# A change to a kernel

A Trainium2 kernel in Tile for eight cores. Each change is traced through the code before it is run; then its result is given, and at the end why.

## The inputs

From the reference program:

~~~python
D_MODEL = 2048
BATCH = 1
SEQ = 256
DEPTH = 2
CHUNK = 64
Q_BLOCK = 128
EPS = 1e-6
N_BRANCH = 3
BRANCH_WIDTH = D_MODEL // 2
A_NOPE = 128
A_ROPE = 64
A_V = 128
A_HEADS = BRANCH_WIDTH // A_V
A_Q_RANK = D_MODEL // 4
A_KV_RANK = D_MODEL // 8
A_ROPE_THETA = 10000.0
B_DK = 64
B_DV = 128
B_HEADS = BRANCH_WIDTH // B_DV
B_ROT = B_DK // 4
B_ROPE_THETA = 500000.0
C_DH = 128
C_HEADS = BRANCH_WIDTH // C_DH
C_LEFT_CHUNKS = 8
C_BAND = (C_LEFT_CHUNKS + 1) * CHUNK
C_REL_MAX = 128
C_N_REL = (CHUNK - 1) + C_REL_MAX + 1
IN_SPLITS = (A_Q_RANK, A_KV_RANK, A_ROPE, BRANCH_WIDTH,
             B_HEADS * 2 * B_DK, B_HEADS * 2 * B_DK, B_HEADS * B_DV, BRANCH_WIDTH,
             C_HEADS * C_DH, C_HEADS * C_DH, C_HEADS * C_DH, BRANCH_WIDTH,
             N_BRANCH * D_MODEL)
D_IN = sum(IN_SPLITS)
SPLIT_POINTS = tuple(int(v) for v in np.cumsum(IN_SPLITS)[:-1])
kernel_name = "hybrid_mla_diff_chunkband_block"
_drawn_inputs = setup_float32
def setup_float32(seed: int = 0) -> dict:
    key = jax.random.key(0)
    ks = jax.random.split(key, 18)
    def nrm(k, shape, scale):
        return jax.random.normal(k, shape, jnp.float32) * scale
    def gain(k, shape):
        return 1.0 + 0.02 * jax.random.normal(k, shape, jnp.float32)
    return {
        "x": nrm(ks[0], (BATCH, SEQ, D_MODEL), 1.0),
        "g_pre": gain(ks[1], (DEPTH, D_MODEL)),
        "w_in": nrm(ks[2], (DEPTH, D_MODEL, D_IN), D_MODEL ** -0.5),
        "a_g_cq": gain(ks[3], (DEPTH, A_Q_RANK)),
        "a_g_ckv": gain(ks[4], (DEPTH, A_KV_RANK)),
        "a_w_uq": nrm(ks[5], (DEPTH, A_Q_RANK, A_HEADS * (A_NOPE + A_ROPE)), A_Q_RANK ** -0.5),
        "a_w_ukv": nrm(ks[6], (DEPTH, A_KV_RANK, A_HEADS * (A_NOPE + A_V)), A_KV_RANK ** -0.5),
        "a_g_q": gain(ks[7], (DEPTH, A_NOPE + A_ROPE)),
        "a_g_k": gain(ks[8], (DEPTH, A_NOPE + A_ROPE)),
        "b_g_q": gain(ks[9], (DEPTH, B_DK)),
        "b_g_k": gain(ks[10], (DEPTH, B_DK)),
        "b_lam": nrm(ks[11], (DEPTH, 4, B_DK), 0.1),
        "b_g_sub": gain(ks[12], (DEPTH, B_DV)),
        "c_g_q": gain(ks[13], (DEPTH, C_DH)),
        "c_g_k": gain(ks[14], (DEPTH, C_DH)),
        "c_rel_bias": nrm(ks[15], (DEPTH, C_HEADS, C_N_REL), 0.2),
        "w_branch": nrm(ks[16], (DEPTH, N_BRANCH, BRANCH_WIDTH, D_MODEL), BRANCH_WIDTH ** -0.5),
        "w_out": nrm(ks[17], (DEPTH, D_MODEL, D_MODEL), D_MODEL ** -0.5),
    }
def setup_float32(seed=0):
    import zlib
    import numpy as np
    out = dict(_drawn_inputs(seed))
    spreads = {}
    factors = {'g_pre': 3.761,
     'a_g_cq': 8.0,
     'a_g_ckv': 8.0,
     'a_g_q': 8.0,
     'a_g_k': 8.0,
     'b_g_q': 7.198,
     'b_g_k': 6.957,
     'b_g_sub': 8.0,
     'c_g_q': 8.0,
     'c_g_k': 8.0,
     'c_rel_bias': 4.613}
    for name, (base, spread) in spreads.items():
        noise = np.random.default_rng([zlib.crc32(name.encode()), seed]).standard_normal(out[name].shape)
        drawn = base * np.exp(spread * noise) if base else spread * noise
        out[name] = jnp.asarray(drawn.astype(out[name].dtype))
    for name, factor in factors.items():
        out[name] = (out[name] * factor).astype(out[name].dtype)
    return out
def setup_inputs():
    return {k: jnp.asarray(v).astype(jnp.bfloat16) for k, v in setup_float32(0).items()}
~~~

## The kernel

This version passes the check below. Parts that the changes do not touch are left out, as marked.

~~~python
import math
import ml_dtypes
import numpy as np
import concourse.bass as bass
from concourse import mybir
BF = mybir.dt.bfloat16
F32 = mybir.dt.float32
FR = mybir.dt.float32r
F16 = mybir.dt.float16
I32 = mybir.dt.int32
ALU = mybir.AluOpType
ACTF = mybir.ActivationFunctionType
AX = mybir.AxisListType
EPS = 1e-6
NEG = -1e30
GROUPS = [list(range(8))]
def input_shard_spec():
    ax8 = ("core_a", "core_b", "hbm")
    return {
        "a_w_uq": (None, None, ax8),
        "a_w_ukv": (None, None, ax8),
        "c_rel_bias": (None, ("core_a", "core_b"), None),
        "w_branch": (None, None, None, ax8),
        "w_out": (None, None, ax8),
    }
def _rope_table(dim, theta):
    inv = (1.0 / (np.float32(theta) ** (np.arange(0, dim, 2, dtype=np.float32) / dim))).astype(np.float32)
    ang = np.arange(256, dtype=np.float32)[None, :] * inv[:, None]
    return np.cos(ang), np.sin(ang)
# ... lines 30 to 32 left out
    tb = np.zeros((2, 128, 256), np.float32)
    cb, sb = _rope_table(16, 500000.0)
# ... lines 35 to 81 left out
def kernel(tc, ins, outs):
    nc = tc.nc
    out = outs[0]
    V, S, T, G, SP = nc.vector, nc.scalar, nc.tensor, nc.gpsimd, nc.sync
    mm = T.matmul
    def mmx(*a, **k):
        return T.matmul(*a, skip_group_check=True, **k)
    tfn, tbn, cfn, ccn = _constants()
# ... lines 90 to 93 left out
    rel_d = nc.dram_tensor("rel_ext", [4, 384], BF)
    with tc.sbuf_pool(name="const", bufs=1) as cp, tc.sbuf_pool(name="wts", bufs=1) as wp, \
            tc.sbuf_pool(name="work", bufs=1) as kp, tc.psum_pool(name="ps", bufs=1) as pp:
        def acc(name):
            return pp.tile([128, 512], F32, name=name, tag="acc", bufs=4)
        def sm(name):
            return pp.tile([128, 512], F32, name=name, tag="sm", bufs=4)
        def wk(shape, dt, tag, bufs, name=None):
            return kp.tile(shape, dt, name=name or tag, tag=tag, bufs=bufs)
# ... lines 103 to 106 left out
        ccb = cp.tile([128, 1664], BF, name="ccb")
        SP.dma_start(out=ccb[:, 0:128], in_=cc_d[:, 0:128])
        for c in range(2):
            t = cp.tile([128, 2, 1024], BF, name=f"xn{c}", tag=f"xn{c}")
# ... lines 111 to 113 left out
        gp = cp.tile([128, 128], BF, name="gp")
        V.memset(gp[:], 0.0)
        SP.dma_start(out=gp[0:32, :], in_=ins["g_pre"].rearrange("l (k p) -> (l k) p", p=128))
        tabs = cp.tile([4, 192], BF, name="tabs")
        SP.dma_start(out=tabs[:], in_=ins["c_rel_bias"].rearrange("l h n -> (l h) n"))
        vec = cp.tile([128, 128], BF, name="vec")
        V.memset(vec[:], 0.0)
        R_V = 12
        names = [("aq", "a_g_q", 0, 128), ("aqr", "a_g_q", 128, 64), ("ak", "a_g_k", 0, 128), ("akr", "a_g_k", 128, 64), ("bq", "b_g_q", 0, 64),
                 ("bk", "b_g_k", 0, 64), ("bs", "b_g_sub", 0, 128), ("cq", "c_g_q", 0, 128), ("ck", "c_g_k", 0, 128)]
        rows = {nm: R_V + 2 * i for i, (nm, _, _, _) in enumerate(names)}
        def load_param(eng, nm, src, so, ln):
            d = vec[rows[nm]:rows[nm] + 2, :]
            v_ = ins[src][:, so:so + ln]
            if nm in ("aqr", "akr"):
                eng.dma_start(out=d.rearrange("o (a b) -> o a b", b=16)[:, :, 0:8], in_=v_.rearrange("o (a b) -> o a b", b=8))
            elif nm in ("bq", "bk"):
                eng.dma_start(out=d.rearrange("o (a b) -> o a b", b=64), in_=v_.unsqueeze(1).to_broadcast([2, 2, 64]))
            else:
                eng.dma_start(out=d, in_=v_)
        for a_ in names[4:]:
            load_param(SP, *a_)
        ext = cp.tile([4, 384], BF, name="ext")
# ... lines 137 to 139 left out
        SP.dma_start(out=rel_d[:, :], in_=ext[:])
        pid = SP.partition_id()
# ... lines 142 to 147 left out
        selq, selk = ccb[:, 1280:1408], ccb[:, 1408:1536]
        rotA = ccb[:, 384:512]
        w_in = ins["w_in"]
        W = [{}, {}]
        wvs = [w_in[l].rearrange("(k p) n -> p k n", p=128) for l in range(2)]
        def load_l(l):
            d, wv = W[l], wvs[l]
            t = wp.tile([128, 16, 128], BF, name="wL")
            G.memset(t[:, :, 104:128], 0.0)
            SP.dma_start(out=t[:, :, 0:64], in_=wv[:, :, bass.ds(pid * 64, 64)])
            SP.dma_start(out=t[:, :, 64:96], in_=wv[:, :, bass.ds(pid * 32 + 512, 32)])
            SP.dma_start(out=t[:, :, 96:104], in_=wv[:, :, bass.ds(pid * 8 + 768, 8)])
            d["L"] = [t]
        def load_qk(l):
            d, wv = W[l], wvs[l]
            d["Q"], d["K"] = [], []
            for c in range(4):
                ks = slice(c * 4, c * 4 + 4)
                for nm, s in (("Q", 0), ("K", 1)):
                    t = wp.tile([128, 4, 256], BF, name=f"w{nm}{c}")
                    SP.dma_start(out=t[:], in_=wv[:, ks, bass.ds(bc_off + (1856 + 1024 * s), 256)])
                    d[nm].append(t)
        def load_vz(l):
            d, wv = W[l], wvs[l]
            d["V"], d["Z"] = [], []
            for nm, s in (("V", 2), ("Z", 3)):
                for c in range(2):
                    t = wp.tile([128, 8, 256], BF, name=f"w{nm}{c}")
                    SP.dma_start(out=t[:], in_=wv[:, c * 8:c * 8 + 8, bass.ds(bc_off + (1856 + 1024 * s), 256)])
                    d[nm].append(t)
            t = wp.tile([128, 16, 128], BF, name="wAZ")
            SP.dma_start(out=t[:], in_=wv[:, :, bass.ds(pid * 128 + 832, 128)])
            d["AZ"] = t
        def load_u(l):
            d = W[l]
            t = wp.tile([128, 4, 256], BF, name="wUQ")
            V.memset(t[:, :, 128:256], 0.0)
            tr = wp.tile([128, 4, 192], BF, name="wUQr")
            for t_ in range(4):
                SP.dma_start(out=tr[:, t_, :], in_=ins["a_w_uq"][l].rearrange("(r t p) n -> t r p n", r=8, t=4)[t_])
            V.tensor_copy(t[:, :, 0:128], tr[:, :, 0:128])
            for t_ in range(4):
                V.tensor_copy(t[:, t_, 128:256].rearrange("p (a b) -> p a b", b=16)[:, :, 0:8], tr[:, t_, 128:192].rearrange("p (a b) -> p a b", b=8))
            d["UQ"] = t
            t = wp.tile([128, 2, 256], BF, name="wUKV")
            for t_ in range(2):
                SP.dma_start(out=t[:, t_, :], in_=ins["a_w_ukv"][l].rearrange("(r t p) n -> t r p n", r=8, t=2)[t_])
            d["UKV"] = t
        def gate_load(l):
            for nm, tg in (("wG0", "wG0"), ("wG1", "wG1")):
                t = wp.tile([128, 16, 256], BF, name=nm + "n", tag=tg)
                V.tensor_copy(t[:, 0, 0:1], stG[:, 0, 0:1])
                load_g(l, (int(nm[2]),), t)
            load_o(l)
        def load_g(l, ns, t=None):
            d, wv = W[l], wvs[l]
            d.setdefault("G", {})
            for n in ns:
                if t is None or n != ns[0]:
                    t = wp.tile([128, 16, 256], BF, name=f"wG{n}", tag=f"wG{n % 2}")
                for c in range(2):
                    SP.dma_start(out=t[:, c * 8:c * 8 + 8], in_=wv[:, c * 8:c * 8 + 8, bass.ds(pid * 256 + (10048 + 2048 * n), 256)])
                d["G"][n] = t
        def load_o(l):
            d = W[l]
            d["BR"] = [None] * 3
            for n in (1, 2, 0):
                t = wp.tile([128, 8, 256], BF, name=f"wB{n}")
                SP.dma_start(out=t[:], in_=ins["w_branch"][l, n].rearrange("(k p) n -> p k n", p=128))
                d["BR"][n] = t
            d["O"] = []
            for c in range(2):
                t = wp.tile([128, 8, 256], BF, name=f"wO{c}")
                SP.dma_start(out=t[:], in_=ins["w_out"][l].rearrange("(r c p) n -> p c r n", c=2, p=128)[:, c])
                d["O"].append(t)
        load_l(0)
        load_qk(0)
        hk = rel_d[0:1, :]
        hb = wk([128, 4, 256], BF, "hb", 1)
        SP.dma_start(out=hb[:], in_=bass.AP(tensor=hk.tensor, offset=0, ap=[[1, 128], [384, 4], [1, 256]]))
# ... lines 228 to 236 left out
        for a_ in names[0:4]:
            load_param(G, *a_)
        G.dma_start(out=ccb[:, 128:1664], in_=cc_d[:, 128:1664])
        tff = cp.tile([128, 528], F32, name="tff")
        G.dma_start(out=tff[:], in_=tf_d[bass.ds(gpar, 1), :, :].rearrange("o p n -> p (o n)"))
        tbb = cp.tile([128, 256], BF, name="tbb")
# ... lines 243 to 245 left out
        cff = cp.tile([128, 640], F32, name="cff")
# ... lines 247 to 251 left out
        cosb, sinb = tff[:, 0:256], tff[:, 256:512]
        flagB, flagC = tff[:, 512:513], tff[:, 513:514]
        m01 = [tff[:, 514:515], tff[:, 515:516]]
        alpha, qsc = tff[:, 516:517], tff[:, 517:518]
        R_V = 12
        ones1 = cp.tile([128, 1], BF, name="ones1")
        V.memset(ones1[:], 1.0)
        epst = cp.tile([128, 1], F32, name="epst")
        V.memset(epst[:], EPS)
        onet = cp.tile([128, 1], F32, name="onet")
        V.memset(onet[:], 1.0)
        xg = [cp.tile([128, 8, 256], F16, name=f"xg{c}") for c in range(2)]
        xlo = [cp.tile([128, 8, 256], F16, name=f"xlo{c}", tag=f"exA{c}") for c in range(2)]
        stG = cp.tile([128, 8, 2], F32, name="stG")
        gpre = cp.tile([128, 32], F32, name="gpre")
# ... lines 267 to 269 left out
        stat0 = cp.tile([128, 2, 4], F32, name="stat0")
        def xstat(c, tb):
            junk = wk([128, 512], BF, "t1", 6)
            S.activation(junk[:], xn[c][:, tb, :], ACTF.Square, accum_out=stat0[:, tb, c:c + 1])
        for tb in range(2):
            xstat(0, tb)
        scv = cp.tile([128, 2], F32, name="scv")
        sci = cp.tile([128, 2], I32, name="sci")
# ... lines 278 to 280 left out
        scf = cp.tile([128, 2], I32, name="scf")
        V.tensor_scalar(scf[:], sci[:], 23, None, op0=ALU.logical_shift_left)
        sct = scf[:].bitcast(F32)
        dS = cp.tile([128, 2, 128], BF, name="dS")
        for tb in range(2):
# ... lines 286 to 302 left out
        with tc.issue_after(last_v.ins), tc.issue_after(last_t.ins):
            onesF = cp.tile([128, 128], FR, name="onesF")
            V.memset(onesF[:].bitcast(F32), 1.0)
            o128 = cp.tile([128, 128], FR, name="o128")
            V.memset(o128[:].bitcast(F32), 1.0 / 128)
            onesbcF = cp.tile([128, 128], FR, name="onesbcF")
            V.tensor_copy(onesbcF[:], onesbc)
            ones64F = cp.tile([128, 128], FR, name="ones64F")
            V.tensor_copy(ones64F[:], ccb[:, 256:384])
            selS = cp.tile([128, 128], FR, name="selS")
            V.tensor_copy(selS[:], ccb[:, 1536:1664])
            ones_b = cp.tile([128, 128], BF, name="ones_b")
            V.memset(ones_b[:], 1.0)
            scB = cp.tile([128, 256], F32, name="scB")
# ... lines 317 to 320 left out
            sc2 = cp.tile([128, 2], F32, name="sc2")
            V.tensor_tensor(sc2[:], sct, sct, op=ALU.mult)
            gv = cp.tile([128, 64], F32, name="gv")
# ... lines 324 to 326 left out
            def gcol(nm, l):
                r = rows[nm] + l
                return gv[:, r:r + 1]
            xr = cp.tile([128, 2, 256], F32, name="xr0")
# ... lines 331 to 335 left out
            xrg = cp.tile([128, 2, 256], F32, name="xrg")
            for cb in range(2):
                V.scalar_tensor_tensor(xrg[:, cb, :], xr[:, cb, :], gv[:, 30 + cb:31 + cb], scB[:], op0=ALU.mult, op1=ALU.mult)
            Fb = cp.tile([128, 4, 256], BF, name="Fb")
# ... lines 340 to 345 left out
            ls = cp.tile([128, 4], F32, name="ls")
            V.reduce_sum(ls[:], lp[:], axis=AX.X)
            le = cp.tile([128, 4], F32, name="le")
# ... lines 349 to 351 left out
            for l in range(2):
                cf_ = cp.tile([128, 2], F32, name=f"coef{l}")
                V.memset(cf_[:, 0:1], 1.0)
                d = cp.tile([128, 1], F32, name=f"lamd{l}")
# ... lines 356 to 359 left out
                gg = cp.tile([128, 8], F32, name=f"gg{l}")
                tmp = cp.tile([128, 4], F32, name=f"ggt{l}")
# ... lines 362 to 373 left out
                gl_ = cp.tile([128, 1], F32, name=f"glat{l}")
# ... lines 375 to 377 left out
            def layer_tables(l):
                k, gg = lyr[l], lyr[l]["gg"]
                for nm, sc, base in (("q", gg[:, 0:1], cosb), ("k", gg[:, 1:2], cosb), ("aq", gg[:, 6:7], cff[:, 128:384]), ("ak", gcol("akr", l), cff[:, 128:384])):
                    t = cp.tile([128, 256], F32, name=f"ct{nm}{l}", tag=f"ct{nm}")
                    V.tensor_scalar(t[:], base, sc, None, op0=ALU.mult)
                    k["c" + nm] = t
                for nm, sc, base in (("q", gg[:, 0:1], rotT), ("k", gg[:, 1:2], rotT), ("aq", gg[:, 6:7], rotA), ("ak", gcol("akr", l), rotA)):
                    t = cp.tile([128, 128], FR, name=f"rt{nm}{l}", tag=f"rt{nm}")
                    V.tensor_scalar(t[:], base, sc, None, op0=ALU.mult)
                    k["r" + nm] = t
            layer_tables(0)
        def bc2(ap, n=2):
            return ap.unsqueeze(1).to_broadcast([128, n, 256])
        def v2(t, n=256):
            return t.rearrange("p (a b) -> p a b", b=n)
        yG = [cp.tile([128, 8, 256], F16, name=f"yG{c}", tag=f"xn{c}") for c in range(2)]
        gB = [cp.tile([128, 8, 256], F16, name=f"gB{c}", tag=f"exA{c}") for c in range(2)]
        gA = cp.tile([128, 8, 256], F16, name="gA")
        stsum = cp.tile([128, 2], F32, name="stsum0")
        V.reduce_sum(stsum[:], stat0[:], axis=AX.X)
        for l in range(2):
            w, k = W[l], lyr[l]
            korder = [(r, cb) for r in range(8) for cb in range(2)] if l == 0 else [(r, cb) for cb in range(2) for r in range(8)]
            def xk(r, cb):
                return xg[cb][:, r, :]
            def wc(lst, r, cb):
                kb = 2 * r + cb
                per = 16 // len(lst)
                return lst[kb // per][:, kb % per]
            pair = l == 0
            def split(src, tag, p=slice(0, 128), n=512, dt=F16, eng=None):
                hi = wk([128, n], dt, tag + "h", 1)
                S.copy(hi[p, :], src)
                lo = wk([128, n], dt, {"qA": "q0l", "kA": "q1l"}.get(tag, tag + "l"), 1)
                V.tensor_tensor(lo[p, :], src, hi[p, :], op=ALU.subtract)
                return [hi, lo]
            def terms(a, b):
                return [(a[0], b[0])] + ([(a[0], b[1]), (a[1], b[0])] if pair else [])
# ... lines 416 to 418 left out
            for i, (r, cb) in enumerate(korder):
                for m_, xx in enumerate(xs_):
                    mm(psL[:, 0:256], w["L"][0][:, 2 * r + cb, :], xx[cb][:, r, :], start=i == 0 and m_ == 0, stop=i == 15 and m_ == np_ - 1)
# ... lines 422 to 431 left out
            latG = [cp.tile([128, 7, 256], ldt, name=f"latG{l}{i}", tag=f"latG{i}") for i in range(np_)]
            with tc.collective(replica_groups=GROUPS, shared_outs=[t[:] for t in latG], sems=np_) as cc:
                ninc = [cc.remote_dma_broadcast_einops(latG[i][:], lsnd[i][0:112, :], remote_sem=cc.sems[i], repeat="R (t p) f -> S (R p) t f", sizes={"t": 7, "p": 16}) for i in range(np_)]
                for i in range(np_):
                    cc.wait_inc(cc.sems[i], ninc[i], acquire=[latG[i][:]])
            for i, (r, cb) in enumerate(korder):
                for m_, xx in enumerate(xs_):
                    f, e = i == 0 and m_ == 0, i == 15 and m_ == np_ - 1
                    for p_, lst in ((psQ, w["Q"]), (psK, w["K"])):
                        for j in range(2):
                            mmx(p_[:, j * 256:j * 256 + 256], wc(lst, r, cb)[:, j * 128:j * 128 + 128], xx[cb][:, r, :], start=f and j == 0, stop=e)
# ... lines 443 to 463 left out
            def qknorm(psq, ct, rt, which):
                u = wk([128, 512], FR, "u", 2)
                S.copy(u[:], psq[:])
                sq = wk([128, 512], FR, "sq", 2)
                S.activation(sq[:], psq[:], ACTF.Square)
                pss = sm("pss")
                mm(pss[:], onesbcF[:], sq[:], start=True, stop=True)
                psr = sm("psr")
                mm(psr[:], rt[:], u[:], start=True, stop=True)
                v = wk([128, 512], F32, "fv", 2)
                V.tensor_tensor(v2(v[:]), v2(pss[:]), bc2(epsxB), op=ALU.add)
                S.activation(v[:], v[:], ACTF.Ln)
                S.activation(v[:], v[:], ACTF.Exp, scale=-0.5)
                t1 = wk([128, 512], F32, "ft", 2)
                V.tensor_tensor(v2(t1[:]), v2(psq[:]), bc2(ct[:]), op=ALU.mult)
                t2 = wk([128, 512], F32, "ft2", 1)
                V.tensor_tensor(v2(t2[:]), v2(psr[:]), bc2(sinb), op=ALU.mult)
                V.tensor_tensor(t1[:], t1[:], t2[:], op=ALU.add)
                if which == "k":
                    if pair:
                        V.tensor_tensor(t1[:], t1[:], v[:], op=ALU.mult)
                        return split(t1[:], "kt")
                    kt = wk([128, 512], F16, "kth", 1)
                    V.tensor_tensor(kt[:], t1[:], v[:], op=ALU.mult)
                    return [kt]
                res = []
                if pair:
                    V.tensor_tensor(t1[:], t1[:], v[:], op=ALU.mult)
                for i in range(2):
                    q = wk([128, 512], F16, f"q{i}h", 1)
                    if pair:
                        S.activation(q[:], t1[:], ACTF.Copy, scale=m01[i])
                        ql = wk([128, 512], F16, f"q{i}l", 1)
                        V.scalar_tensor_tensor(ql[:], t1[:], m01[i], q[:], op0=ALU.mult, op1=ALU.subtract)
                        res.append([q, ql])
                    else:
                        V.scalar_tensor_tensor(q[:], t1[:], m01[i], v[:], op0=ALU.mult, op1=ALU.mult)
                        res.append([q])
                return res
            qT = qknorm(psQ, k["cq"], k["rq"], "q")
            kT = qknorm(psK, k["ck"], k["rk"], "k")
            psV = acc("psV")
# ... lines 506 to 509 left out
            for tb in range(2):
                V.tensor_scalar(vt[:, tb, :], psV[:, tb * 256:tb * 256 + 256], st4[:, tb:tb + 1], None, op0=ALU.mult)
            psm = sm("psm")
            for i in range(np_):
                mm(psm[:, 0:256], selq, latG[i][:, 6, :], start=i == 0, stop=i == np_ - 1)
            for i in range(np_):
                mm(psm[:, 256:512], selk, latG[i][:, 6, :], start=i == 0, stop=i == np_ - 1)
            epl = wk([128, 512], F32, "epl", 1)
            V.scalar_tensor_tensor(v2(epl[:]), v2(psm[:]), EPS, bc2(epsxE[:]), op0=ALU.mult, op1=ALU.add)
            psk2 = sm("psk2")
            for tb in range(2):
                for i in range(np_):
                    mm(psk2[:, tb:tb + 1], latG[i][:, 6, tb * 128:tb * 128 + 128], selk[:, 0:1], start=i == 0, stop=i == np_ - 1)
            skv = wk([128, 2], F32, "skv", 1)
            V.tensor_tensor(skv[:], psk2[:, 0:2], st4[:, 2:4], op=ALU.add)
            S.activation(skv[:], skv[:], ACTF.Ln)
            S.activation(skv[:], skv[:], ACTF.Exp, scale=-0.5)
            psva = sm("psva")
            for tb in range(2):
                for m_ in range(2 * np_):
                    i, t_ = m_ // 2, m_ % 2
                    mm(psva[:, tb * 128:tb * 128 + 128], latG[i][:, 4 + t_, tb * 128:tb * 128 + 128], w["UKV"][:, t_, 128:256], start=m_ == 0, stop=m_ == 2 * np_ - 1)
            va = wk([128, 2, 128], F16, "va", 1)
            for tb in range(2):
                V.tensor_scalar(va[:, tb, :], psva[:, tb * 128:tb * 128 + 128], skv[:, tb:tb + 1], None, op0=ALU.mult)
            psq = sm("psq")
            for h_ in range(2):
                for m_ in range(4 * np_):
                    i, t_ = m_ // 4, m_ % 4
                    mm(psq[:, h_ * 256:h_ * 256 + 256], w["UQ"][:, t_, h_ * 128:h_ * 128 + 128], latG[i][:, t_, :], start=m_ == 0, stop=m_ == 4 * np_ - 1)
            psk = sm("psk")
            for m_ in range(2 * np_):
                i, t_ = m_ // 2, m_ % 2
                mm(psk[:, 0:256], w["UKV"][:, t_, 0:128], latG[i][:, 4 + t_, :], start=m_ == 0, stop=m_ == 2 * np_ - 1)
            krf = wk([128, 256], FR, "t1", 6)
            if pair:
                krs = wk([128, 256], F32, "t1", 6)
                V.tensor_tensor(krs[:], latG[0][:, 6, :], latG[1][:, 6, :], op=ALU.add)
                V.tensor_copy(krf[:], krs[:])
                krs = krs[:]
            else:
                V.tensor_copy(krf[:], latG[0][:, 6, :])
                krs = latG[0][:, 6, :]
            def anorm(psn, rope_src, ro, rope_f, gn, ct, rt, epsr, tag):
                sq = wk([128, 512], FR, "sq", 2)
                S.activation(sq[:, 0:256], psn, ACTF.Square)
                S.activation(sq[:, 256:512], rope_src, ACTF.Square)
                pss = sm("pss")
                mm(pss[:, 0:256], o128[:], sq[:, 0:256], start=True, stop=True)
                mm(pss[:, 256:512], ones64F[:], sq[:, 256:512], start=True, stop=True)
                psr = sm("psr")
                mm(psr[:, 0:256], rt[:], rope_f, start=True, stop=True)
                v = wk([128, 512], F32, "fv", 2)
                V.tensor_tensor(v[:, 0:256], pss[:, 0:256], epsr[0], op=ALU.add)
                V.tensor_tensor(v[:, 256:512], pss[:, 256:512], epsr[1], op=ALU.add)
                S.activation(v[:], v[:], ACTF.Ln)
                S.activation(v[:], v[:], ACTF.Exp, scale=-0.5)
                t1 = wk([128, 512], F32, "ft", 2)
                V.tensor_tensor(t1[:, 256:512], rope_src, ct[:], op=ALU.mult)
                t2 = wk([128, 512], F32, "ft2", 1)
                V.tensor_tensor(t2[:, 0:256], psr[:, 0:256], sinA, op=ALU.mult)
                V.tensor_tensor(t1[:, 256:512], t1[:, 256:512], t2[:, 0:256], op=ALU.add)
                o = t1 if pair else wk([128, 512], F16, tag + "h", 1)
                V.scalar_tensor_tensor(o[:, 0:256], psn, gn, v[:, 0:256], op0=ALU.mult, op1=ALU.mult)
                V.tensor_tensor(o[:, 256:512], t1[:, 256:512], v[:, 256:512], op=ALU.mult)
                return split(o[:], tag) if pair else [o]
            sinA = cff[:, 384:640]
            ur = wk([128, 512], FR, "u", 2)
            S.copy(ur[:, 0:256], psq[:, 256:512])
            qA = anorm(psq[:, 0:256], psq[:, 256:512], None, ur[:, 0:256], k["gaq"], k["caq"], k["raq"], (epl[:, 0:256], epl[:, 0:256]), "qA")
            kA = anorm(psk[:, 0:256], krs, None, krf[:], k["gak"], k["cak"], k["rak"], (epl[:, 256:512], epsxB), "kA")
            def sigm(ps_, n, dst):
                z = wk([128, 512], F32, "ft", 2)
                V.tensor_tensor(v2(z[:, 0:n * 256]), v2(ps_[:, 0:n * 256]), bc2(rstdB, n), op=ALU.mult)
                zc = wk([128, 512], F32, "fzc", 2)
                V.tensor_scalar(zc[:, 0:n * 256], z[:, 0:n * 256], -40.0, None, op0=ALU.max)
                S.activation(zc[:, 0:n * 256], zc[:, 0:n * 256], ACTF.Exp, scale=-1.0)
                S.activation(zc[:, 0:n * 256], zc[:, 0:n * 256], ACTF.Ln, bias=onet[:])
                if dst is not None:
                    S.activation(dst, zc[:, 0:n * 256], ACTF.Exp, scale=-1.0)
                    return None
                S.activation(zc[:, 0:n * 256], zc[:, 0:n * 256], ACTF.Exp, scale=-1.0)
                return z, zc
# ... lines 593 to 617 left out
            def attend(P, D, n, vv, po):
                pst = sm("pst")
                for s_, (kb, qb) in enumerate(((0, 0), (0, 1), (1, 1))):
                    for i in range(n):
                        mm(pst[:, s_ * 128:s_ * 128 + 128], P[qb][i][:, kb * 128:kb * 128 + 128], D[qb][i][:], start=i == 0, stop=i == n - 1)
                pT = wk([128, 384], F16, "pT", 2)
                S.copy(pT[:], pst[:, 0:384])
                mmx(po, vv(0), pT[:, 0:256], start=True, stop=False)
                mmx(po[:, 128:256], vv(1), pT[:, 256:384], start=False, stop=True)
            psO = sm("psO")
            for j in range(2):
                P, D = [], []
# ... lines 630 to 650 left out
            psZ = acc("psAZ")
# ... lines 652 to 659 left out
            P, D = [], []
# ... lines 661 to 685 left out
            with tc.collective(replica_groups=GROUPS, shared_outs=[gB[0][:], gB[1][:], gA[:]], sems=3) as cc:
                ninc = [cc.remote_dma_broadcast_einops(gg_[:], src_, remote_sem=cc.sems[i], repeat="R p f -> S p R f")
                        for i, (gg_, src_) in enumerate(((gB[0], brBC[:, 0, :]), (gB[1], brBC[:, 1, :]), (gA, brA[:])))]
                for i, gg_ in enumerate((gB[0], gB[1], gA)):
                    cc.wait_inc(cc.sems[i], ninc[i], acquire=[gg_[:]])
            def bact(n, h):
                if n == 0:
                    return gA[:, h, :]
                return gB[h % 2][:, 2 * (h // 2) + (n - 1), :]
            with tc.collective(replica_groups=GROUPS, shared_outs=[yG[0][:], yG[1][:]], sems=2) as cc:
                ninc = []
                for cb in range(2):
                    tn = {}
                    for n in (1, 2, 0):
                        psY = (acc if cb == 0 else sm)("psY")
                        for h in range(8):
                            mm(psY[:, 0:256], w["BR"][n][:, h, cb * 128:cb * 128 + 128], bact(n, h), start=h == 0, stop=h == 7)
                        t = wk([128, 256], F32, "t1", 6)
                        V.tensor_tensor(t[:], psY[:, 0:256], gates[n][:, cb * 256:cb * 256 + 256], op=ALU.mult)
                        tn[n] = t
                        if n == 2:
                            V.tensor_tensor(tn[1][:], tn[1][:], tn[2][:], op=ALU.add)
                    yl = wk([128, 256], F16, f"yl{cb}", 1)
                    V.tensor_tensor(yl[:], tn[1][:], tn[0][:], op=ALU.add)
# ... lines 710 to 712 left out
            if l == 0:
# ... lines 714 to 719 left out
                x1 = cp.tile([128, 2, 256], F32, name="x1")
# ... lines 721 to 743 left out
                stsum = cp.tile([128, 2], F32, name="stsum1")
                V.reduce_sum(stsum[:], stG[:].rearrange("p r t -> p t r"), axis=AX.X)
            else:
                og = [cp.tile([128, 8, 256], BF, name=f"og{c}", tag=f"exA{c}") for c in range(2)]
# ... lines 748 to 765 left out
~~~

## The check

Each version is built for the chip and then run in the instruction-level simulator with its race detector on. The run must end, and the outputs must be finite and agree with the reference within bounds. A version can fail by a data race, a semaphore race, a deadlock, NaN or inf, wrong values, a read of memory that it has not written, or a refusal by the build. The simulator fills memory that was never written with NaN and refuses most reads of bytes that still belong to an earlier tile. Tile gives a tile its slot at its first write; tiles of one tag take their slots in the order in which the code first writes them, while other ready work may be reordered; a deadlock over slots is found when the kernel is built. The race detector takes semaphore waits and drains, with what follows from them, as order. Queue order serves between TensorE's matmuls and transposes, except in the row-tile case below; on another engine it does not order a compute instruction's write after an earlier compute instruction's read, whatever the distance. It also counts as data races, when nothing orders them, two engines on one PSUM bank and 32-partition quadrant, reads included; two matmuls from different row tiles of one tiling mode into one bank and quadrant; and two Pool instructions in which different Q7 cores both read or both write the same 16 partitions, the cores being counted from each operand's start partition. A wait on an engine's compute instruction covers its earlier compute instructions. Most reads of SBUF or PSUM bytes last written under another tensor's name are refused, padding included.

## Change 1, to the kernel above

~~~diff
--- before.py
+++ after.py
@@ -131,13 +131,10 @@
                 eng.dma_start(out=d.rearrange("o (a b) -> o a b", b=64), in_=v_.unsqueeze(1).to_broadcast([2, 2, 64]))
             else:
                 eng.dma_start(out=d, in_=v_)
-        for a_ in names[4:]:
-            load_param(SP, *a_)
         ext = cp.tile([4, 384], BF, name="ext")
         V.tensor_copy(ext[:, 127:319], tabs[:, ::-1])
         V.tensor_copy(ext[:, 0:127], tabs[:, 191:192].to_broadcast([4, 127]))
         V.tensor_copy(ext[:, 319:384], tabs[:, 0:1].to_broadcast([4, 65]))
-        SP.dma_start(out=rel_d[:, :], in_=ext[:])
         pid = SP.partition_id()
         par = SP.snap(pid & 1)
         half = SP.snap(pid >> 1)
@@ -185,20 +182,24 @@
             tr = wp.tile([128, 4, 192], BF, name="wUQr")
             for t_ in range(4):
                 SP.dma_start(out=tr[:, t_, :], in_=ins["a_w_uq"][l].rearrange("(r t p) n -> t r p n", r=8, t=4)[t_])
-            V.tensor_copy(t[:, :, 0:128], tr[:, :, 0:128])
-            for t_ in range(4):
-                V.tensor_copy(t[:, t_, 128:256].rearrange("p (a b) -> p a b", b=16)[:, :, 0:8], tr[:, t_, 128:192].rearrange("p (a b) -> p a b", b=8))
+            d["UQc"] = (t, tr)
             d["UQ"] = t
             t = wp.tile([128, 2, 256], BF, name="wUKV")
             for t_ in range(2):
                 SP.dma_start(out=t[:, t_, :], in_=ins["a_w_ukv"][l].rearrange("(r t p) n -> t r p n", r=8, t=2)[t_])
             d["UKV"] = t
+        def copy_u(l):
+            t, tr = W[l]["UQc"]
+            V.tensor_copy(t[:, :, 0:128], tr[:, :, 0:128])
+            for t_ in range(4):
+                V.tensor_copy(t[:, t_, 128:256].rearrange("p (a b) -> p a b", b=16)[:, :, 0:8], tr[:, t_, 128:192].rearrange("p (a b) -> p a b", b=8))
         def gate_load(l):
             for nm, tg in (("wG0", "wG0"), ("wG1", "wG1")):
                 t = wp.tile([128, 16, 256], BF, name=nm + "n", tag=tg)
                 V.tensor_copy(t[:, 0, 0:1], stG[:, 0, 0:1])
                 load_g(l, (int(nm[2]),), t)
-            load_o(l)
+            with tc.issue_after(W[l]["Gd"].ins):
+                load_o(l)
         def load_g(l, ns, t=None):
             d, wv = W[l], wvs[l]
             d.setdefault("G", {})
@@ -206,7 +207,7 @@
                 if t is None or n != ns[0]:
                     t = wp.tile([128, 16, 256], BF, name=f"wG{n}", tag=f"wG{n % 2}")
                 for c in range(2):
-                    SP.dma_start(out=t[:, c * 8:c * 8 + 8], in_=wv[:, c * 8:c * 8 + 8, bass.ds(pid * 256 + (10048 + 2048 * n), 256)])
+                    d["Gd"] = SP.dma_start(out=t[:, c * 8:c * 8 + 8], in_=wv[:, c * 8:c * 8 + 8, bass.ds(pid * 256 + (10048 + 2048 * n), 256)])
                 d["G"][n] = t
         def load_o(l):
             d = W[l]
@@ -221,9 +222,12 @@
                 SP.dma_start(out=t[:], in_=ins["w_out"][l].rearrange("(r c p) n -> p c r n", c=2, p=128)[:, c])
                 d["O"].append(t)
         load_l(0)
+        for a_ in names[4:]:
+            load_param(SP, *a_)
+        SP.dma_start(out=rel_d[:, :], in_=ext[:])
         load_qk(0)
         hk = rel_d[0:1, :]
-        hb = wk([128, 4, 256], BF, "hb", 1)
+        hb = wk([128, 4, 256], BF, "ft", 2)
         SP.dma_start(out=hb[:], in_=bass.AP(tensor=hk.tensor, offset=0, ap=[[1, 128], [384, 4], [1, 256]]))
         load_u(0)
         load_vz(0)
@@ -405,11 +409,13 @@
                 per = 16 // len(lst)
                 return lst[kb // per][:, kb % per]
             pair = l == 0
+            wdt, wtag = (F32, "f") if pair else (F16, "h")
+            last = {}
             def split(src, tag, p=slice(0, 128), n=512, dt=F16, eng=None):
                 hi = wk([128, n], dt, tag + "h", 1)
                 S.copy(hi[p, :], src)
                 lo = wk([128, n], dt, {"qA": "q0l", "kA": "q1l"}.get(tag, tag + "l"), 1)
-                V.tensor_tensor(lo[p, :], src, hi[p, :], op=ALU.subtract)
+                last["v"] = V.tensor_tensor(lo[p, :], src, hi[p, :], op=ALU.subtract)
                 return [hi, lo]
             def terms(a, b):
                 return [(a[0], b[0])] + ([(a[0], b[1]), (a[1], b[0])] if pair else [])
@@ -418,7 +424,7 @@
             np_ = len(xs_)
             for i, (r, cb) in enumerate(korder):
                 for m_, xx in enumerate(xs_):
-                    mm(psL[:, 0:256], w["L"][0][:, 2 * r + cb, :], xx[cb][:, r, :], start=i == 0 and m_ == 0, stop=i == 15 and m_ == np_ - 1)
+                    last_l = mm(psL[:, 0:256], w["L"][0][:, 2 * r + cb, :], xx[cb][:, r, :], start=i == 0 and m_ == 0, stop=i == 15 and m_ == np_ - 1)
             sqL = wk([128, 256], FR, "t1", 6)
             S.activation(sqL[:], psL[:, 0:256], ACTF.Square)
             psSt = sm("psSt")
@@ -434,12 +440,13 @@
                 ninc = [cc.remote_dma_broadcast_einops(latG[i][:], lsnd[i][0:112, :], remote_sem=cc.sems[i], repeat="R (t p) f -> S (R p) t f", sizes={"t": 7, "p": 16}) for i in range(np_)]
                 for i in range(np_):
                     cc.wait_inc(cc.sems[i], ninc[i], acquire=[latG[i][:]])
-            for i, (r, cb) in enumerate(korder):
-                for m_, xx in enumerate(xs_):
-                    f, e = i == 0 and m_ == 0, i == 15 and m_ == np_ - 1
-                    for p_, lst in ((psQ, w["Q"]), (psK, w["K"])):
-                        for j in range(2):
-                            mmx(p_[:, j * 256:j * 256 + 256], wc(lst, r, cb)[:, j * 128:j * 128 + 128], xx[cb][:, r, :], start=f and j == 0, stop=e)
+            with tc.issue_after(last_l.ins):
+                for i, (r, cb) in enumerate(korder):
+                    for m_, xx in enumerate(xs_):
+                        f, e = i == 0 and m_ == 0, i == 15 and m_ == np_ - 1
+                        for p_, lst in ((psQ, w["Q"]), (psK, w["K"])):
+                            for j in range(2):
+                                mmx(p_[:, j * 256:j * 256 + 256], wc(lst, r, cb)[:, j * 128:j * 128 + 128], xx[cb][:, r, :], start=f and j == 0, stop=e)
             if l == 0:
                 load_l(1)
                 load_qk(1)
@@ -474,110 +481,42 @@
                 V.tensor_tensor(v2(v[:]), v2(pss[:]), bc2(epsxB), op=ALU.add)
                 S.activation(v[:], v[:], ACTF.Ln)
                 S.activation(v[:], v[:], ACTF.Exp, scale=-0.5)
-                t1 = wk([128, 512], F32, "ft", 2)
-                V.tensor_tensor(v2(t1[:]), v2(psq[:]), bc2(ct[:]), op=ALU.mult)
-                t2 = wk([128, 512], F32, "ft2", 1)
-                V.tensor_tensor(v2(t2[:]), v2(psr[:]), bc2(sinb), op=ALU.mult)
-                V.tensor_tensor(t1[:], t1[:], t2[:], op=ALU.add)
+                t1 = wk([128, 512 if pair else 1024], wdt, "ft", 2)[:, 0:512]
+                V.tensor_tensor(v2(t1), v2(psq[:]), bc2(ct[:]), op=ALU.mult)
+                t2 = wk([128, 512 if pair else 1024], wdt, "ft2", 1)[:, 0:512]
+                V.tensor_tensor(v2(t2), v2(psr[:]), bc2(sinb), op=ALU.mult)
+                V.tensor_tensor(t1, t1, t2, op=ALU.add)
                 if which == "k":
                     if pair:
-                        V.tensor_tensor(t1[:], t1[:], v[:], op=ALU.mult)
-                        return split(t1[:], "kt")
+                        V.tensor_tensor(t1, t1, v[:], op=ALU.mult)
+                        return split(t1, "kt")
                     kt = wk([128, 512], F16, "kth", 1)
-                    V.tensor_tensor(kt[:], t1[:], v[:], op=ALU.mult)
+                    last["v"] = V.tensor_tensor(kt[:], t1, v[:], op=ALU.mult)
                     return [kt]
                 res = []
                 if pair:
-                    V.tensor_tensor(t1[:], t1[:], v[:], op=ALU.mult)
+                    V.tensor_tensor(t1, t1, v[:], op=ALU.mult)
                 for i in range(2):
                     q = wk([128, 512], F16, f"q{i}h", 1)
                     if pair:
-                        S.activation(q[:], t1[:], ACTF.Copy, scale=m01[i])
+                        S.activation(q[:], t1, ACTF.Copy, scale=m01[i])
                         ql = wk([128, 512], F16, f"q{i}l", 1)
-                        V.scalar_tensor_tensor(ql[:], t1[:], m01[i], q[:], op0=ALU.mult, op1=ALU.subtract)
+                        V.scalar_tensor_tensor(ql[:], t1, m01[i], q[:], op0=ALU.mult, op1=ALU.subtract)
                         res.append([q, ql])
                     else:
-                        V.scalar_tensor_tensor(q[:], t1[:], m01[i], v[:], op0=ALU.mult, op1=ALU.mult)
+                        V.scalar_tensor_tensor(q[:], t1, m01[i], v[:], op0=ALU.mult, op1=ALU.mult)
                         res.append([q])
                 return res
             qT = qknorm(psQ, k["cq"], k["rq"], "q")
             kT = qknorm(psK, k["ck"], k["rk"], "k")
+            kT_last = last["v"]
             psV = acc("psV")
             for tb in range(2):
                 for i, (r, cb) in enumerate(korder):
                     mm(psV[:, tb * 256:tb * 256 + 256], xk(r, cb)[:, tb * 128:tb * 128 + 128], wc(w["V"], r, cb), start=i == 0, stop=i == 15)
             vt = wk([128, 2, 256], F16, "vt", 1)
             for tb in range(2):
-                V.tensor_scalar(vt[:, tb, :], psV[:, tb * 256:tb * 256 + 256], st4[:, tb:tb + 1], None, op0=ALU.mult)
-            psm = sm("psm")
-            for i in range(np_):
-                mm(psm[:, 0:256], selq, latG[i][:, 6, :], start=i == 0, stop=i == np_ - 1)
-            for i in range(np_):
-                mm(psm[:, 256:512], selk, latG[i][:, 6, :], start=i == 0, stop=i == np_ - 1)
-            epl = wk([128, 512], F32, "epl", 1)
-            V.scalar_tensor_tensor(v2(epl[:]), v2(psm[:]), EPS, bc2(epsxE[:]), op0=ALU.mult, op1=ALU.add)
-            psk2 = sm("psk2")
-            for tb in range(2):
-                for i in range(np_):
-                    mm(psk2[:, tb:tb + 1], latG[i][:, 6, tb * 128:tb * 128 + 128], selk[:, 0:1], start=i == 0, stop=i == np_ - 1)
-            skv = wk([128, 2], F32, "skv", 1)
-            V.tensor_tensor(skv[:], psk2[:, 0:2], st4[:, 2:4], op=ALU.add)
-            S.activation(skv[:], skv[:], ACTF.Ln)
-            S.activation(skv[:], skv[:], ACTF.Exp, scale=-0.5)
-            psva = sm("psva")
-            for tb in range(2):
-                for m_ in range(2 * np_):
-                    i, t_ = m_ // 2, m_ % 2
-                    mm(psva[:, tb * 128:tb * 128 + 128], latG[i][:, 4 + t_, tb * 128:tb * 128 + 128], w["UKV"][:, t_, 128:256], start=m_ == 0, stop=m_ == 2 * np_ - 1)
-            va = wk([128, 2, 128], F16, "va", 1)
-            for tb in range(2):
-                V.tensor_scalar(va[:, tb, :], psva[:, tb * 128:tb * 128 + 128], skv[:, tb:tb + 1], None, op0=ALU.mult)
-            psq = sm("psq")
-            for h_ in range(2):
-                for m_ in range(4 * np_):
-                    i, t_ = m_ // 4, m_ % 4
-                    mm(psq[:, h_ * 256:h_ * 256 + 256], w["UQ"][:, t_, h_ * 128:h_ * 128 + 128], latG[i][:, t_, :], start=m_ == 0, stop=m_ == 4 * np_ - 1)
-            psk = sm("psk")
-            for m_ in range(2 * np_):
-                i, t_ = m_ // 2, m_ % 2
-                mm(psk[:, 0:256], w["UKV"][:, t_, 0:128], latG[i][:, 4 + t_, :], start=m_ == 0, stop=m_ == 2 * np_ - 1)
-            krf = wk([128, 256], FR, "t1", 6)
-            if pair:
-                krs = wk([128, 256], F32, "t1", 6)
-                V.tensor_tensor(krs[:], latG[0][:, 6, :], latG[1][:, 6, :], op=ALU.add)
-                V.tensor_copy(krf[:], krs[:])
-                krs = krs[:]
-            else:
-                V.tensor_copy(krf[:], latG[0][:, 6, :])
-                krs = latG[0][:, 6, :]
-            def anorm(psn, rope_src, ro, rope_f, gn, ct, rt, epsr, tag):
-                sq = wk([128, 512], FR, "sq", 2)
-                S.activation(sq[:, 0:256], psn, ACTF.Square)
-                S.activation(sq[:, 256:512], rope_src, ACTF.Square)
-                pss = sm("pss")
-                mm(pss[:, 0:256], o128[:], sq[:, 0:256], start=True, stop=True)
-                mm(pss[:, 256:512], ones64F[:], sq[:, 256:512], start=True, stop=True)
-                psr = sm("psr")
-                mm(psr[:, 0:256], rt[:], rope_f, start=True, stop=True)
-                v = wk([128, 512], F32, "fv", 2)
-                V.tensor_tensor(v[:, 0:256], pss[:, 0:256], epsr[0], op=ALU.add)
-                V.tensor_tensor(v[:, 256:512], pss[:, 256:512], epsr[1], op=ALU.add)
-                S.activation(v[:], v[:], ACTF.Ln)
-                S.activation(v[:], v[:], ACTF.Exp, scale=-0.5)
-                t1 = wk([128, 512], F32, "ft", 2)
-                V.tensor_tensor(t1[:, 256:512], rope_src, ct[:], op=ALU.mult)
-                t2 = wk([128, 512], F32, "ft2", 1)
-                V.tensor_tensor(t2[:, 0:256], psr[:, 0:256], sinA, op=ALU.mult)
-                V.tensor_tensor(t1[:, 256:512], t1[:, 256:512], t2[:, 0:256], op=ALU.add)
-                o = t1 if pair else wk([128, 512], F16, tag + "h", 1)
-                V.scalar_tensor_tensor(o[:, 0:256], psn, gn, v[:, 0:256], op0=ALU.mult, op1=ALU.mult)
-                V.tensor_tensor(o[:, 256:512], t1[:, 256:512], v[:, 256:512], op=ALU.mult)
-                return split(o[:], tag) if pair else [o]
-            sinA = cff[:, 384:640]
-            ur = wk([128, 512], FR, "u", 2)
-            S.copy(ur[:, 0:256], psq[:, 256:512])
-            qA = anorm(psq[:, 0:256], psq[:, 256:512], None, ur[:, 0:256], k["gaq"], k["caq"], k["raq"], (epl[:, 0:256], epl[:, 0:256]), "qA")
-            kA = anorm(psk[:, 0:256], krs, None, krf[:], k["gak"], k["cak"], k["rak"], (epl[:, 256:512], epsxB), "kA")
+                S.activation(vt[:, tb, :], psV[:, tb * 256:tb * 256 + 256], ACTF.Copy, scale=st4[:, tb:tb + 1])
             def sigm(ps_, n, dst):
                 z = wk([128, 512], F32, "ft", 2)
                 V.tensor_tensor(v2(z[:, 0:n * 256]), v2(ps_[:, 0:n * 256]), bc2(rstdB, n), op=ALU.mult)
@@ -648,6 +587,77 @@
             V.tensor_tensor(v[:], v[:], zbc[:], op=ALU.mult)
             brBC = wk([128, 2, 256], F16, "brBC", 1)
             V.scalar_tensor_tensor(brBC[:].rearrange("p a b -> p (a b)"), psO[:], k["gsub"], v[:], op0=ALU.mult, op1=ALU.mult)
+            with tc.issue_after(kT_last.ins):
+                copy_u(l)
+            psm = sm("psm")
+            for i in range(np_):
+                mm(psm[:, 0:256], selq, latG[i][:, 6, :], start=i == 0, stop=i == np_ - 1)
+            for i in range(np_):
+                mm(psm[:, 256:512], selk, latG[i][:, 6, :], start=i == 0, stop=i == np_ - 1)
+            epl = wk([128, 512], F32, "epl", 1)
+            V.scalar_tensor_tensor(v2(epl[:]), v2(psm[:]), EPS, bc2(epsxE[:]), op0=ALU.mult, op1=ALU.add)
+            psk2 = sm("psk2")
+            for tb in range(2):
+                for i in range(np_):
+                    mm(psk2[:, tb:tb + 1], latG[i][:, 6, tb * 128:tb * 128 + 128], selk[:, 0:1], start=i == 0, stop=i == np_ - 1)
+            skv = wk([128, 2], F32, "skv", 1)
+            V.tensor_tensor(skv[:], psk2[:, 0:2], st4[:, 2:4], op=ALU.add)
+            S.activation(skv[:], skv[:], ACTF.Ln)
+            S.activation(skv[:], skv[:], ACTF.Exp, scale=-0.5)
+            psva = sm("psva")
+            for tb in range(2):
+                for m_ in range(2 * np_):
+                    i, t_ = m_ // 2, m_ % 2
+                    mm(psva[:, tb * 128:tb * 128 + 128], latG[i][:, 4 + t_, tb * 128:tb * 128 + 128], w["UKV"][:, t_, 128:256], start=m_ == 0, stop=m_ == 2 * np_ - 1)
+            va = wk([128, 2, 128], F16, "va", 1)
+            for tb in range(2):
+                S.activation(va[:, tb, :], psva[:, tb * 128:tb * 128 + 128], ACTF.Copy, scale=skv[:, tb:tb + 1])
+            psq = sm("psq")
+            for h_ in range(2):
+                for m_ in range(4 * np_):
+                    i, t_ = m_ // 4, m_ % 4
+                    mm(psq[:, h_ * 256:h_ * 256 + 256], w["UQ"][:, t_, h_ * 128:h_ * 128 + 128], latG[i][:, t_, :], start=m_ == 0, stop=m_ == 4 * np_ - 1)
+            psk = sm("psk")
+            for m_ in range(2 * np_):
+                i, t_ = m_ // 2, m_ % 2
+                mm(psk[:, 0:256], w["UKV"][:, t_, 0:128], latG[i][:, 4 + t_, :], start=m_ == 0, stop=m_ == 2 * np_ - 1)
+            krf = wk([128, 256], FR, "t1", 6)
+            if pair:
+                krs = wk([128, 256], F32, "t1", 6)
+                V.tensor_tensor(krs[:], latG[0][:, 6, :], latG[1][:, 6, :], op=ALU.add)
+                V.tensor_copy(krf[:], krs[:])
+                krs = krs[:]
+            else:
+                V.tensor_copy(krf[:], latG[0][:, 6, :])
+                krs = latG[0][:, 6, :]
+            def anorm(psn, rope_src, ro, rope_f, gn, ct, rt, epsr, tag):
+                sq = wk([128, 512], FR, "sq", 2)
+                S.activation(sq[:, 0:256], psn, ACTF.Square)
+                S.activation(sq[:, 256:512], rope_src, ACTF.Square)
+                pss = sm("pss")
+                mm(pss[:, 0:256], o128[:], sq[:, 0:256], start=True, stop=True)
+                mm(pss[:, 256:512], ones64F[:], sq[:, 256:512], start=True, stop=True)
+                psr = sm("psr")
+                mm(psr[:, 0:256], rt[:], rope_f, start=True, stop=True)
+                v = wk([128, 512], F32, "fv", 2)
+                V.tensor_tensor(v[:, 0:256], pss[:, 0:256], epsr[0], op=ALU.add)
+                V.tensor_tensor(v[:, 256:512], pss[:, 256:512], epsr[1], op=ALU.add)
+                S.activation(v[:], v[:], ACTF.Ln)
+                S.activation(v[:], v[:], ACTF.Exp, scale=-0.5)
+                t1 = wk([128, 512], F32, "ft", 2)
+                V.tensor_tensor(t1[:, 256:512], rope_src, ct[:], op=ALU.mult)
+                t2 = wk([128, 512], F32, "ft2", 1)
+                V.tensor_tensor(t2[:, 0:256], psr[:, 0:256], sinA, op=ALU.mult)
+                V.tensor_tensor(t1[:, 256:512], t1[:, 256:512], t2[:, 0:256], op=ALU.add)
+                o = t1 if pair else wk([128, 512], F16, tag + "h", 1)
+                V.scalar_tensor_tensor(o[:, 0:256], psn, gn, v[:, 0:256], op0=ALU.mult, op1=ALU.mult)
+                V.tensor_tensor(o[:, 256:512], t1[:, 256:512], v[:, 256:512], op=ALU.mult)
+                return split(o[:], tag) if pair else [o]
+            sinA = cff[:, 384:640]
+            ur = wk([128, 512], FR, "u", 2)
+            S.copy(ur[:, 0:256], psq[:, 256:512])
+            qA = anorm(psq[:, 0:256], psq[:, 256:512], None, ur[:, 0:256], k["gaq"], k["caq"], k["raq"], (epl[:, 0:256], epl[:, 0:256]), "qA")
+            kA = anorm(psk[:, 0:256], krs, None, krf[:], k["gak"], k["cak"], k["rak"], (epl[:, 256:512], epsxB), "kA")
             psZ = acc("psAZ")
             for i, (r, cb) in enumerate(korder):
                 mm(psZ[:, 0:256], w["AZ"][:, 2 * r + cb, :], xk(r, cb), start=i == 0, stop=i == 15)
@@ -694,19 +704,22 @@
                 return gB[h % 2][:, 2 * (h // 2) + (n - 1), :]
             with tc.collective(replica_groups=GROUPS, shared_outs=[yG[0][:], yG[1][:]], sems=2) as cc:
                 ninc = []
+                def project(n, cb):
+                    psY = (acc if cb == 0 else sm)("psY")
+                    for h in range(8):
+                        mm(psY[:, 0:256], w["BR"][n][:, h, cb * 128:cb * 128 + 128], bact(n, h), start=h == 0, stop=h == 7)
+                    t = wk([128, 256], F32, "t1", 6)
+                    V.tensor_tensor(t[:], psY[:, 0:256], gates[n][:, cb * 256:cb * 256 + 256], op=ALU.mult)
+                    return t
+                part = []
                 for cb in range(2):
-                    tn = {}
-                    for n in (1, 2, 0):
-                        psY = (acc if cb == 0 else sm)("psY")
-                        for h in range(8):
-                            mm(psY[:, 0:256], w["BR"][n][:, h, cb * 128:cb * 128 + 128], bact(n, h), start=h == 0, stop=h == 7)
-                        t = wk([128, 256], F32, "t1", 6)
-                        V.tensor_tensor(t[:], psY[:, 0:256], gates[n][:, cb * 256:cb * 256 + 256], op=ALU.mult)
-                        tn[n] = t
-                        if n == 2:
-                            V.tensor_tensor(tn[1][:], tn[1][:], tn[2][:], op=ALU.add)
+                    ta, tb_ = project(1, cb), project(2, cb)
+                    V.tensor_tensor(ta[:], ta[:], tb_[:], op=ALU.add)
+                    part.append(ta)
+                for cb in range(2):
+                    t = project(0, cb)
                     yl = wk([128, 256], F16, f"yl{cb}", 1)
-                    V.tensor_tensor(yl[:], tn[1][:], tn[0][:], op=ALU.add)
+                    V.tensor_tensor(yl[:], part[cb][:], t[:], op=ALU.add)
                     ninc.append(cc.remote_dma_broadcast_einops(yG[cb][:], yl[:], remote_sem=cc.sems[cb], repeat="R p f -> S p R f"))
                 for cb in range(2):
                     cc.wait_inc(cc.sems[cb], ninc[cb], acquire=[yG[cb][:]])
~~~

### Trace

1. The diff in order:
- The `names[4:]` loads and the `rel_d` write move from before `pid` to after `load_l(0)`.
- The wUQr to wUQ copies leave `load_u` for `copy_u`.
- `load_o` inside `gate_load` gets an order edge behind `Gd`.
- `hb` moves from tag hb to tag ft (2 buffers).
- `last`, `last_l` and `kT_last` record instructions; the Q/K matmuls are queued behind `last_l`.
- qknorm's `t1`, `t2` become F16 `[128, 1024]` tiles sliced to 512 in layer 1.
- `vt` and `va` scaling goes from VectorE to ScalarE.
- The branch A block (psm to kA) moves behind `brBC`, with `copy_u(l)` in front.
- The branch projection is regrouped through `project`.

2. Do the moved loads still feed their readers? `ext` is filled from `tabs` by three copies covering 0:127, 127:319 and 319:384, all before `SP.dma_start(out=rel_d[:, :], in_=ext[:])`. The `hb` load still follows in the code. Its largest index is 127 + 3*384 + 255 = 1534, inside 1536. Both are DMAs, and the Trainium skill ("DMA: Bandwidth & Descriptors") says one queue does not order them, so a completion wait is needed. Tile derives that wait from the accesses to `rel_d`, and the move keeps writer before reader. The `vec` memset still precedes the loads, and the gains are read much later, for `gv`.

3. Does `hb` fit tag ft? It takes 4*256*2 = 2048 bytes; `[128, 512]` F32 is 2048 bytes. It holds one ft slot from its DMA until its last read. That read is on a left-out line, but no ft tile is needed to produce it on any printed setup line. The first q `t1` can take the second slot; the k `t1` waits for the first to be released. No printed dependence closes a cycle.

4. `t1` in layer 1: 1024*2 = 2048 bytes, so the slot size is unchanged. Only columns 0:512 are written and read, so the other half is never touched. `v2(t1)` rearranges 512 columns into [2, 256]. The adds stay out of PSUM and write F16 to SBUF, which is legal. Could F16 overflow or lose too much? The sums are projections times gains of about 7 or 8, tens to hundreds against 65504; `q` and `kt` were rounded to F16 already. One or two extra half-ulp roundings, about 5e-4 relative, join a rounding of the same size. Layer 0 keeps F32 and its hi/lo split.

5. ScalarE scaling: `S.activation(vt[:, tb, :], psV[...], ACTF.Copy, scale=st4[:, tb:tb + 1])` reads PSUM and a [P, 1] scale, the form already used with `m01[i]`. Output is F16 in SBUF. `skv` is F32; the line making `st4` is left out, so its dtype cannot be confirmed. For `va`, `skv` is finished by the Ln and Exp on ScalarE; a same-engine read of the scale needs a real wait, and Tile tracks that write-read pair.

6. Who writes wUQ before its matmuls? `load_u` zeroes 128:256 and loads `tr`; `copy_u` writes 0:128 and then the eight of sixteen columns in each group. The pad columns keep the zeros. The `psq` matmuls follow `copy_u(l)` in the code, so RAW is tracked. `UQc` is stored per layer. `kT_last` is set in layer 0 by `split(t1, "kt")` and in layer 1 by the `kt` multiply, both before use, and both are VectorE instructions like the copies.

7. Could `load_u(1)` now sit in the code ahead of `copy_u(0)`? Its line is left out. If it did, the layer 1 memset would wait for the one wUQ slot, while the layer 0 copies and matmuls depend on nothing from it. The layer 0 tile was first written earlier, so tag order holds. The old code had the same shape: `qA` low took tag q0l while the `qT` low readers came later. An order edge from layer 1 work to the layer 0 block appears on no printed line.

8. Slots of the moved block. sm has 4: `psq` and `psk` stay alive, and each anorm adds `pss` and `psr`, making 4. `psO` is last read by the `brBC` instruction in front of the block, so it drains. Tag t1 has 6, and `krf`, `krs` hold 2. Tag ft: sigm's `z` for branches B and C can be consumed ahead of the `brBC` product; the first anorm takes one slot and the second another, each released after its split in layer 0 and after its last multiply in layer 1. `split` for qA and kA takes q0l and q1l, whose `qT` readers now lie in front. `sinA`, `epl`, `va`, `qA`, `kA` are defined before branch A's attention, and no printed B/C line reads them.

9. Does latG live too long? Its last readers move later in layer 0, but layer 1's latG is a new tile of the same tag in `shared_outs`. A peer may write it only once the collective's ready signal follows the slot's release. Layer 1 also needs the yG exchange, which needs branch A.

10. Order edges: `last_l` is the 32nd matmul of `psL` in layer 0 (np_ = 2 there, as both latG tiles require) and the 16th in layer 1. The Q/K matmuls come after it and `psL` needs nothing from them. The start rule is unchanged: start only on j == 0 of the first trip, so j == 1 overwrites clear bits of that bank. In `gate_load`, `load_g` sets `d["Gd"]` before `W[l]["Gd"].ins` is read. The gate DMAs wait for wG slots and nothing that `load_o(l)` loads is needed to free those.

11. Projection: t1 tiles go (1,0), (2,0), (1,1), (2,1), (0,0), (0,1): six for six slots, with `part` holding two. `psY` uses three acc slots and three sm slots. For cb = 0, `yl` = (n1 + n2) + n0, the same sum and order as before; cb = 1 likewise. `project(0, cb)` reads gA, the others gB, all acquired above. Semaphore indices 0 and 1 and the `ninc` order stay the same.

12. No fault follows from the printed lines. The riskiest new access is the late wUQ fill; it closes on `copy_u(l)` standing before the `psq` matmuls with per-layer `UQc`. Left over are the unseen place of `load_u(1)` and layer 1's extra F16 rounding. The forecast is a pass.

Verdict before the run: it passes the check (chance of passing: 82 in 100).

### Result

The version passed the check.

## Why change 1 passed

A near version was refused by the build:

~~~text
ValueError: Not enough space for pool "work" with 70.03125 kb per partition, max_allocated=0 in MemoryType.SB. There was 63.03125 kb per partition left
Pool allocated at kernel.py:110
~~~

From that version to this one:

~~~diff
--- before.py
+++ after.py
@@ -228,5 +228,5 @@
         load_qk(0)
         hk = rel_d[0:1, :]
-        hb = wk([128, 4, 256], BF, "hb", 1)
+        hb = wk([128, 4, 256], BF, "ft", 2)
         SP.dma_start(out=hb[:], in_=bass.AP(tensor=hk.tensor, offset=0, ap=[[1, 128], [384, 4], [1, 256]]))
         load_u(0)
@@ -482,28 +482,28 @@
                 S.activation(v[:], v[:], ACTF.Ln)
                 S.activation(v[:], v[:], ACTF.Exp, scale=-0.5)
-                t1 = wk([128, 512], wdt, wtag + "t", 2)
-                V.tensor_tensor(v2(t1[:]), v2(psq[:]), bc2(ct[:]), op=ALU.mult)
-                t2 = wk([128, 512], wdt, wtag + "t2", 1)
-                V.tensor_tensor(v2(t2[:]), v2(psr[:]), bc2(sinb), op=ALU.mult)
-                V.tensor_tensor(t1[:], t1[:], t2[:], op=ALU.add)
+                t1 = wk([128, 512 if pair else 1024], wdt, "ft", 2)[:, 0:512]
+                V.tensor_tensor(v2(t1), v2(psq[:]), bc2(ct[:]), op=ALU.mult)
+                t2 = wk([128, 512 if pair else 1024], wdt, "ft2", 1)[:, 0:512]
+                V.tensor_tensor(v2(t2), v2(psr[:]), bc2(sinb), op=ALU.mult)
+                V.tensor_tensor(t1, t1, t2, op=ALU.add)
                 if which == "k":
                     if pair:
-                        V.tensor_tensor(t1[:], t1[:], v[:], op=ALU.mult)
-                        return split(t1[:], "kt")
+                        V.tensor_tensor(t1, t1, v[:], op=ALU.mult)
+                        return split(t1, "kt")
                     kt = wk([128, 512], F16, "kth", 1)
-                    last["v"] = V.tensor_tensor(kt[:], t1[:], v[:], op=ALU.mult)
+                    last["v"] = V.tensor_tensor(kt[:], t1, v[:], op=ALU.mult)
                     return [kt]
                 res = []
                 if pair:
-                    V.tensor_tensor(t1[:], t1[:], v[:], op=ALU.mult)
+                    V.tensor_tensor(t1, t1, v[:], op=ALU.mult)
                 for i in range(2):
                     q = wk([128, 512], F16, f"q{i}h", 1)
                     if pair:
-                        S.activation(q[:], t1[:], ACTF.Copy, scale=m01[i])
+                        S.activation(q[:], t1, ACTF.Copy, scale=m01[i])
                         ql = wk([128, 512], F16, f"q{i}l", 1)
-                        V.scalar_tensor_tensor(ql[:], t1[:], m01[i], q[:], op0=ALU.mult, op1=ALU.subtract)
+                        V.scalar_tensor_tensor(ql[:], t1, m01[i], q[:], op0=ALU.mult, op1=ALU.subtract)
                         res.append([q, ql])
                     else:
-                        V.scalar_tensor_tensor(q[:], t1[:], m01[i], v[:], op0=ALU.mult, op1=ALU.mult)
+                        V.scalar_tensor_tensor(q[:], t1, m01[i], v[:], op0=ALU.mult, op1=ALU.mult)
                         res.append([q])
                 return res
@@ -709,5 +709,5 @@
                     for h in range(8):
                         mm(psY[:, 0:256], w["BR"][n][:, h, cb * 128:cb * 128 + 128], bact(n, h), start=h == 0, stop=h == 7)
-                    t = wk([128, 256], F32, "yt", 4)
+                    t = wk([128, 256], F32, "t1", 6)
                     V.tensor_tensor(t[:], psY[:, 0:256], gates[n][:, cb * 256:cb * 256 + 256], op=ALU.mult)
                     return t
~~~

The place where it could most easily have broken is SBUF space. The message gives the rule: pool "work" asked for 70.03125 kb per partition with 63.03125 kb left, 7 KiB too much.

In the near version three choices took tags of their own, hb as in the kernel before the change and the others new:
- `"hb", 1` holds 4*256*2 = 2048 bytes.
- In layer 1, `wtag + "t", 2` and `wtag + "t2", 1` become ht and ht2. At 512*2 = 1024 bytes a slot they take 3 KiB, beside ft and ft2, which stay.
- `"yt", 4` holds 4 slots of 256*4 = 1024 bytes, 4 KiB.

Together that is 9 KiB. This version puts all of them on tags that exist already, and no slot grows. `hb` is 2048 bytes, as an ft slot of `[128, 512]` F32. `wk([128, 512 if pair else 1024], wdt, "ft", 2)[:, 0:512]` is 2048 bytes in both dtypes. The projection tile is 1024 bytes, as `krf` in t1. So 70.03125 - 9 = 61.03125 kb fits with 2 kb over.

Sharing by tag also needs slots that come free. `project` makes six t1 tiles for six slots, and the two in `part` are read by the `yl` adds. The `hb` slot is released after its last read, which no printed ft tile feeds.

On a chip. No chip run of this version is shown, and a pass in the simulator leaves that open.

The trace in hindsight. The forecast was right. Steps 3 and 4 decided it on space: `hb` and the F16 `t1` are both 2048 bytes, the ft slot size. Step 11 counted the t1 slots but not their bytes (1024 each), and the trace never weighed the separate tags that sharing avoids; step 12 named the wUQ fill as riskiest instead.

Step 4 is false in "One or two extra half-ulp roundings": layer 1 stores three F16 results before `q` or `kt`, namely the `t1` product, the `t2` product and their sum.

Steps 7, 8 and 10 rested partly on left-out lines: the place of `load_u(1)`, the readers of `qT`, sigm's `z` users, and `np_` in layer 1. The pass settles those doubts for the simulator, and the F16 rounding for the check's bounds.

To carry over. When a change adds a scratch tile to a nearly full pool, multiply bytes by `bufs` for each new tag. If it borrows an existing tag instead, check that its bytes do not exceed that tag's slot and that enough earlier tiles there can be released to leave a slot free when the new one is needed.
